# A change to a kernel

A Trainium2 kernel in Tile. Each change is traced through the code before it is run; then its result is given, and at the end why.

## The reference

~~~python
import math
import jax, jax.numpy as jnp
from jax import lax
import numpy as np
D_MODEL = 1024
BATCH = 1
SEQ = 1024
DEPTH = 1
GRID_W = 64
N_HEADS_A = 8
HEAD_DIM = 64
W_ATTN = N_HEADS_A * HEAD_DIM
WIN_H = 8
WIN_W = 16
N_BLOCKS_B = 8
BLOCK_W = 64
W_LRU = N_BLOCKS_B * BLOCK_W
CONV_W = 4
C_LRU = 8.0
SPLITS = (W_ATTN, W_ATTN, W_ATTN, W_ATTN, W_LRU, W_LRU, D_MODEL, D_MODEL)
D_IN = sum(SPLITS)
ALPHA = (2 * DEPTH) ** 0.25
BETA = (8 * DEPTH) ** -0.25
LN_EPS = 1e-5
kernel_name = "hybrid_natten_rglru_deepnorm_encoder"
def layer_norm(x, g, b):
    xf = x.astype(jnp.float32)
    mu = jnp.mean(xf, axis=-1, keepdims=True)
    var = jnp.mean(jnp.square(xf - mu), axis=-1, keepdims=True)
    y = (xf - mu) * lax.rsqrt(var + LN_EPS)
    return (y * g.astype(jnp.float32) + b.astype(jnp.float32)).astype(x.dtype)
def neighbourhood_attention(q, k, v, rpb):
    B, S, H, Dh = q.shape
    rows = S // GRID_W
    kh = min(WIN_H, rows)
    r = jnp.arange(rows)
    c = jnp.arange(GRID_W)
    rs = jnp.clip(r - kh // 2, 0, rows - kh)
    cs = jnp.clip(c - WIN_W // 2, 0, GRID_W - WIN_W)
    key_r = rs[:, None] + jnp.arange(kh)[None, :]
    key_c = cs[:, None] + jnp.arange(WIN_W)[None, :]
    dr = key_r - r[:, None] + (WIN_H - 1)
    dc = key_c - c[:, None] + (WIN_W - 1)
    n_keys = kh * WIN_W
    scale = Dh ** -0.5
    q_rows = (q * scale).reshape(B, rows, GRID_W, H, Dh).transpose(1, 0, 2, 3, 4)
    def row_fn(args):
        q_row, kr, drr = args
        idx = (kr[None, :, None] * GRID_W + key_c[:, None, :]).reshape(GRID_W, n_keys)
        k_g = k[:, idx]
        v_g = v[:, idx]
        bias = rpb[:, drr[:, None, None], dc[None, :, :]]
        bias = bias.transpose(0, 2, 1, 3).reshape(H, GRID_W, n_keys).astype(jnp.float32)
        s = jnp.einsum('bqhd,bqnhd->bhqn', q_row, k_g).astype(jnp.float32) + bias[None]
        p = jax.nn.softmax(s, axis=-1).astype(v.dtype)
        return jnp.einsum('bhqn,bqnhd->bqhd', p, v_g)
    o = lax.map(row_fn, (q_rows, key_r, dr))
    return o.transpose(1, 0, 2, 3, 4).reshape(B, S, H * Dh)
def centred_depthwise_conv(u, w, b):
    S = u.shape[1]
    left = CONV_W // 2
    up = jnp.pad(u, ((0, 0), (left, CONV_W - 1 - left), (0, 0)))
    out = sum(up[:, j:j + S] * w[j] for j in range(CONV_W))
    return out + b
def _lin_combine(e1, e2):
    a1, b1 = e1
    a2, b2 = e2
    return a1 * a2, a2 * b1 + b2
def rg_lru(x, w_gate, b_gate, lam, reverse):
    B, S, W = x.shape
    xb = x.reshape(B, S, N_BLOCKS_B, BLOCK_W)
    g = jnp.einsum('bsnd,gnde->gbsne', xb, w_gate) + b_gate[:, None, None]
    g = jax.nn.sigmoid(g.astype(jnp.float32)).reshape(2, B, S, W)
    r_gate, i_gate = g[0], g[1]
    log_a = -C_LRU * jax.nn.softplus(-lam.astype(jnp.float32)) * r_gate
    a = jnp.exp(log_a)
    mult = jnp.sqrt(-jnp.expm1(2.0 * log_a))
    first = S - 1 if reverse else 0
    pos = jnp.arange(S)[None, :, None]
    mult = jnp.where(pos == first, 1.0, mult)
    bx = mult * i_gate * x.astype(jnp.float32)
    _, h = lax.associative_scan(_lin_combine, (a, bx), axis=1, reverse=reverse)
    return h.astype(x.dtype)
def hybrid_layer(x, w_in, rpb, conv_w, conv_b, gate_w, gate_b, lam, w_ba, w_bb, b_merge, w_out, ln_g, ln_b):
    B, S, D = x.shape
    proj = x @ w_in
    offs = list(np.cumsum(SPLITS)[:-1])
    q, k, v, z_a, u, z_b, g_a, g_b = jnp.split(proj, offs, axis=-1)
    hs = (B, S, N_HEADS_A, HEAD_DIM)
    attn = neighbourhood_attention(q.reshape(hs), k.reshape(hs), v.reshape(hs), rpb)
    y_a = attn * jax.nn.silu(z_a)
    u = centred_depthwise_conv(u, conv_w, conv_b)
    h = rg_lru(u, gate_w[0], gate_b[0], lam[0], False) + rg_lru(u, gate_w[1], gate_b[1], lam[1], True)
    y_b = h * jax.nn.silu(z_b)
    m = jax.nn.sigmoid(g_a + b_merge[0]) * (y_a @ w_ba) + jax.nn.sigmoid(g_b + b_merge[1]) * (y_b @ w_bb)
    out = m @ w_out
    return layer_norm(ALPHA * x + out, ln_g, ln_b)
def setup_inputs(seed: int = 0) -> dict:
    key = jax.random.key(seed)
    ks = jax.random.split(key, 16)
    f32 = jnp.float32
    D = D_MODEL
    x = jax.random.normal(ks[0], (BATCH, SEQ, D), f32)
    emb_ln_g = 1.0 + 0.01 * jax.random.normal(ks[1], (D,), f32)
    emb_ln_b = 0.01 * jax.random.normal(ks[2], (D,), f32)
    w_in = jax.random.normal(ks[3], (DEPTH, D, D_IN), f32) * D ** -0.5
    rpb = 0.1 * jax.random.normal(ks[4], (DEPTH, N_HEADS_A, 2 * WIN_H - 1, 2 * WIN_W - 1), f32)
    conv_w = jax.random.normal(ks[5], (DEPTH, CONV_W, W_LRU), f32) * CONV_W ** -0.5
    conv_b = 0.01 * jax.random.normal(ks[6], (DEPTH, W_LRU), f32)
    lru_gate_w = jax.random.normal(ks[7], (DEPTH, 2, 2, N_BLOCKS_B, BLOCK_W, BLOCK_W), f32) * BLOCK_W ** -0.5
    lru_gate_b = 0.01 * jax.random.normal(ks[8], (DEPTH, 2, 2, N_BLOCKS_B, BLOCK_W), f32)
    a_c = jax.random.uniform(ks[9], (DEPTH, 2, W_LRU), f32, 0.9, 0.999)
    a_base = a_c ** (1.0 / C_LRU)
    lru_lambda = jnp.log(a_base) - jnp.log1p(-a_base)
    w_branch_attn = jax.random.normal(ks[10], (DEPTH, W_ATTN, D), f32) * (W_ATTN ** -0.5) * BETA
    w_branch_lru = jax.random.normal(ks[11], (DEPTH, W_LRU, D), f32) * (W_LRU ** -0.5) * BETA
    b_merge = 0.01 * jax.random.normal(ks[12], (DEPTH, 2, D), f32)
    w_out = jax.random.normal(ks[13], (DEPTH, D, D), f32) * (D ** -0.5) * BETA
    ln_g = 1.0 + 0.01 * jax.random.normal(ks[14], (DEPTH, D), f32)
    ln_b = 0.01 * jax.random.normal(ks[15], (DEPTH, D), f32)
    return {"x": x, "emb_ln_g": emb_ln_g, "emb_ln_b": emb_ln_b, "w_in": w_in, "rpb": rpb,
            "conv_w": conv_w, "conv_b": conv_b, "lru_gate_w": lru_gate_w, "lru_gate_b": lru_gate_b,
            "lru_lambda": lru_lambda, "w_branch_attn": w_branch_attn, "w_branch_lru": w_branch_lru,
            "b_merge": b_merge, "w_out": w_out, "ln_g": ln_g, "ln_b": ln_b}
def reference(x, emb_ln_g, emb_ln_b, w_in, rpb, conv_w, conv_b, lru_gate_w, lru_gate_b, lru_lambda,
              w_branch_attn, w_branch_lru, b_merge, w_out, ln_g, ln_b):
    h = layer_norm(x, emb_ln_g, emb_ln_b)
    for l in range(DEPTH):
        h = hybrid_layer(h, w_in[l], rpb[l], conv_w[l], conv_b[l], lru_gate_w[l], lru_gate_b[l],
                         lru_lambda[l], w_branch_attn[l], w_branch_lru[l], b_merge[l], w_out[l],
                         ln_g[l], ln_b[l])
    return h
_drawn_inputs = setup_inputs
def setup_inputs(seed=0):
    import zlib
    import numpy as np
    out = dict(_drawn_inputs(seed))
    spreads = {}
    factors = {'emb_ln_g': 5.257,
     'emb_ln_b': 4.091,
     'rpb': 8.0,
     'conv_b': 5.943,
     'lru_gate_b': 64.0,
     'w_branch_attn': 3.997,
     'b_merge': 35.963,
     'ln_g': 33.115,
     'ln_b': 32.956}
    for name, (base, spread) in spreads.items():
        noise = np.random.default_rng([zlib.crc32(name.encode()), seed]).standard_normal(out[name].shape)
        drawn = base * np.exp(spread * noise) if base else spread * noise
        out[name] = __import__('jax').numpy.asarray(drawn.astype(out[name].dtype))
    for name, factor in factors.items():
        out[name] = (out[name] * factor).astype(out[name].dtype)
    return out
~~~

## The kernel

This version passes the check below. Parts that the changes do not touch are left out, as marked.

~~~python
import itertools
import math
from contextlib import ExitStack
import concourse.bass as bass
import concourse.tile as tile
from concourse import mybir
from concourse._compat import with_exitstack
from concourse.masks import make_identity
F32 = mybir.dt.float32
F32R = mybir.dt.float32r
AF = mybir.ActivationFunctionType
ALU = mybir.AluOpType
P = 128
S = 1024
D = 1024
NK = D // P
H = 8
DH = 64
GR, GC = 16, 64
NT = S // P
HALF = 512
ALPHA = 2.0 ** 0.25
EPS = 1e-5
TWICE = 4.0
C_LRU = 8.0
N_PAIR = 17
WARM = 18, 4, 6
CONV_AT = (14, 31, 52, 73)
# ... lines 29 to 35 stand in the diff
BLOCKS = (1, 0, 6, 4, 3, 2, 5, 7)
SCORES = (0, 1, 2, 5, 6, 7, 3, 4)
PV_LAG = 3
FILL = (16, 20, 20, 20, 20, 20, 20, 20, 12)
BIAS_W = 7 * P
SM_CW, SM_CB, SM_GB, SM_LAM, SM_BM, SM_LN, SM_N = 0, 16, 20, 36, 44, 60, 76
HALVES = ((slice(0, 64), slice(64, P)), (slice(64, P), slice(0, 64)))
TILES = [(slice(0, GR), slice(8 * i, 8 * i + 8)) for i in range(NT)]
def near(t):
    return range(max(t - 1, 0), min(t + 2, NT))
def tiled(ap, n):
    return ap[:, n * HALF:(n + 1) * HALF].rearrange("p (j r c) -> p j r c", r=GR, c=8)
def gridded(ap, n):
    return ap.rearrange("p (r j c) -> p j r c", r=GR, c=8)[:, 4 * n:4 * n + 4]
@with_exitstack
def encoder_kernel(ctx, tc, x, xt, gb1, gb, w_qk, w_v, w_s, w_ba, w_bb, w_gate, smalls, bias, w_out, out):
    nc = tc.nc
    V, A, G, PE, SP = nc.vector, nc.scalar, nc.gpsimd, nc.tensor, nc.sync
# ... lines 54 to 58 left out
    dram = tc.alloc_tile_pool(name="dram", bufs=1, space=bass.MemoryType.DRAM)
# ... lines 60 to 65 left out
    places = itertools.chain((0, 1, 2, 3, 0, 1, 3, 0, 3, 2, 1, 3, 2, 0, 1), itertools.cycle((2, 3, 0, 1)))
# ... lines 67 to 72 left out
    h_d = dram.tile([NT, P, D], F32, name="h_d")
    v_d = dram.tile([4, P, NT, 4 * DH], F32, name="v_d")
    q_d = dram.tile([H // 2, P, 2, S], F32, name="q_d")
    k_d = dram.tile([H // 2, P, 2, S], F32, name="k_d")
    rs_d = dram.tile([H, NT, P], F32, name="rs_d")
# ... lines 78 to 89 left out
    kept = cst.tile([P, 8], F32, name="kept")
# ... lines 91 to 93 left out
    def pair(pl, shape, name, **kw):
        return [pl.tile(shape, F32R, name=f"{name}_{c}", **({**kw, "tag": kw["tag"] + c} if "tag" in kw else kw))
# ... lines 96 to 103 left out
    def mm3(o, ops, quantum=None, first=True, last=True):
        prods = [p for (lh, ll), (rh, rl) in ops for p in ((lh, rh), (ll, rh), (lh, rl))]
        for i, (a, b) in enumerate(prods):
# ... lines 107 to 110 left out
    def run(gen):
        for _ in gen:
            pass
    OPS = ("a11", "a12", "s2", "s1", "s3", "s4", "a22")
    INTO = dict(s2="a11", s3="a11", a22="a11", s4="s1")
    wpl = pool("wpl", "right")
    ln = pool("ln", "right")
    order = tc.manual_schedule(engines={V.engine, A.engine, G.engine, SP.engine})
    order.__enter__()
    v_tags = [f"w{o}{c}" for o in OPS for c in "hl"] + ["a11", "a22"]
    wv = [[wsp.tile([P, HALF], F32R, tag=t, bufs=2 if t == "a22" else 1, name=f"wv{c}{k}")
           for k, t in enumerate(v_tags[8 * c:8 * c + 8])] for c in range(2)]
# ... lines 123 to 126 left out
    zero = wsp.tile([P, P], mybir.dt.bfloat16, tag="a21", name="zero")
# ... lines 128 to 130 left out
    def qk_load(m):
        qk_s[m] = wpl.tile([P, NK, P], F32, tag="ws", bufs=1, name=f"wqk{m}_s")
        SP.dma_start(qk_s[m][:], w_qk[m])
# ... lines 134 to 136 left out
    def qk_lo(m):
        hi, lo = qk_w[m]
        lo_of(G, lo[:], qk_s.pop(m)[:], hi[:])
# ... lines 140 to 143 left out
    def load_x(i):
        xs[i] = ln.tile([P, D], F32, tag="x", bufs=5, name=f"x{i}")
        if i < 2:
            for sl in halves:
                SP.dma_start(xs[i][:, sl], x[i][:, sl])
        else:
            SP.dma_start(xs[i][:], x[i])
    def load_wv(c):
        for part in ((0,), (1,)) if c == 0 else ((0, 1),):
            k = 2 * (c % 2) + part[0]
            SP.dma_start(wvs[c // 2][:, k:k + len(part), :], w_v[c][:, part[0]:part[-1] + 1])
    def wv_hi(k):
        A.copy(wv[0][k][:], wvs[k // 4][:, k % 4, :])
    def wv_lo(k):
        lo_of(G, wv[1][k][:], wvs[k // 4][:, k % 4, :], wv[0][k][:])
    def warm_up(n):
        for _ in range(n):
            PE.matmul(clock[:, :P], zero[:], zero[:], start=True, stop=True)
    gps = [[psg.tile([P, HALF], F32, name=f"gps{z}{c}") for c in range(2)] for z in range(2)]
    halves = [slice(c * HALF, (c + 1) * HALF) for c in range(2)]
    def gb_spread(z, c):
        for k in range(4):
            r = 8 * z + 4 * c + k
            PE.transpose(gps[z][c][:, k * P:(k + 1) * P], gb_col[:, r:r + 1].to_broadcast([P, P]), ident[:])
    def gb_copy(z, c):
        A.copy(gb_t[z][c][:], gps[z][c][:])
    def ln_stats(i):
# ... lines 171 to 174 left out
        for c in range(2):
            V.bn_stats(st[:, 6 * c:6 * c + 6], xs[i][:, halves[c]])
        V.bn_aggr(mv[:], st[:].rearrange("p (c s) -> p c s", c=2))
        V.tensor_scalar(ve[:, 0:1], mv[:, 1:2], EPS, -0.5, ALU.add, ALU.mult)
    def ln_root(i):
        st, mv, sd, ve = sts[i]
        A.activation(sd, mv[:, 1:2], AF.Sqrt, bias=eps_t[:])
# ... lines 182 to 189 left out
    def ln_v(i, c):
        z, (st, mv, sd, ve), sl = xs[i], sts[i], halves[c]
# ... lines 192 to 195 left out
    def ln_scale(i):
# ... lines 197 to 199 left out
        A.activation(z[:], z[:], AF.Identity, bias=ve[:, 2:3], scale=sd)
    def ln_g(i):
        z = xs[i]
        for c in range(2):
            for w, op in enumerate((ALU.mult, ALU.add)):
                G.tensor_tensor(z[:, halves[c]], z[:, halves[c]], gb_t[w][c][:], op)
    def keep(i):
        SP.dma_start(h_d[i], xs[i][:])
    xts, bcs, bcp, both_xt = {}, {}, {}, [None]
    def load_xt(i):
# ... lines 210 to 213 left out
        SP.dma_start(xts[i], xt[i - 4])
# ... lines 215 to 217 left out
    def sts_rest(i):
        ln_rstd(i)
        st, mv, sd, ve = sts[i]
        V.tensor_scalar(kept[:, 2 * i - 8:2 * i - 7], mv[:, 0:1], -1.0, sd, ALU.mult, ALU.mult)
        V.tensor_copy(kept[:, 2 * i - 7:2 * i - 6], sd)
    def spread(i):
        bcp[i] = pst.tile([P, HALF], F32, tag="bank", name=f"bcp{i}")
        for z, col in enumerate((sts[i][1][:, 0:1], sts[i][2])):
            PE.transpose(bcp[i][:, z * P:(z + 1) * P], col.to_broadcast([P, P]), ident[:])
    def centred(i):
        bcs[i] = wsp.tile([P, 2, P], F32, tag=f"s{i - 3}", name=f"bc{i}")
        A.copy(bcs[i][:], bcp[i][:, :2 * P].rearrange("p (z t) -> p z t", z=2))
        for kk in range(2):
            t = xts[i][:, 4 * kk:4 * kk + 4, :]
            for z, op in enumerate((ALU.subtract, ALU.mult)):
                G.tensor_tensor(t, t, bcs[i][:, z:z + 1, :].to_broadcast([P, 4, P]), op)
    def affine(i):
        for k in range(NK):
            g, b = (sm[:, SM_LN + 8 * z + k:SM_LN + 8 * z + k + 1] for z in range(2))
            A.activation(xts[i][:, k, :], xts[i][:, k, :], AF.Identity, bias=b, scale=g)
# ... lines 238 to 244 left out
    def turn(i, kk):
        tp = tps[i, kk] = bank(f"tp{i}_{kk}")
# ... lines 247 to 249 left out
    def ti(i):
        return slice((i % 4) * P, (i % 4 + 1) * P)
# ... lines 252 to 260 left out
    def f(t, i):
        return t[:, :, ti(i)].bitcast(F32)
    def t_full(i):
        tag = ("a22", "a21", "a12", "a22")[i - 4]
        tt[i, 3] = wsp.tile([P, 4, P], F32, tag=tag, bufs=2 if tag == "a22" else 1, name=f"t3_{i}")[:]
# ... lines 266 to 268 left out
        u0, u1 = xts[i][:, 0:4, :], xts[i][:, 4:8, :]
        V.tensor_tensor(t1, u0, f(B11[0], i), ALU.subtract)
        V.tensor_tensor(t1, t1, f(B11[1], i), ALU.subtract)
        V.tensor_tensor(t2, u1, t1, ALU.subtract)
        V.tensor_tensor(t3, u1, u0, ALU.subtract)
# ... lines 274 to 280 left out
    def t_lo(i, *cs):
        for c in cs:
            lo_of(G, Ts[c][1][:, :, ti(i)], tt[i, c], Ts[c][0][:, :, ti(i)])
    vos, vn = {}, {}
    def v_part(i, kind, ks):
        if i not in vos:
            vos[i], vn[i] = bank(f"v{i}"), 0
        for k in ks:
            a = blocks[k // 4][i // 4][kind == "a"][:, k % 4, ti(i)]
            PE.matmul(vos[i][:], a, wv[kind == "w"][k][:], start=vn[i] == 0, stop=vn[i] == 23)
            vn[i] += 1
    outs = {}
    def v_hi(i):
        vs = outs["v", i] = ln.tile([P, H, 2, DH], F32R, tag="vs", bufs=2, name=f"vs{i}")
        A.copy(vs[:, :, 0, :], vos[i][:].rearrange("p (h d) -> p h d", d=DH))
    def v_lo(i):
        vs = outs["v", i]
        lo_of(V, vs[:, :, 1, :], vos.pop(i)[:].rearrange("p (h d) -> p h d", d=DH), vs[:, :, 0, :])
    def v_store(i):
        SP.dma_start(v_d[:, :, i, :].rearrange("h p c -> p h c"),
                     outs.pop(("v", i))[:].rearrange("p (h e) z d -> p h (e z d)", e=2).bitcast(F32))
    qos = {}
    def q_part(m, n, cols=slice(0, HALF)):
        if (m, n) not in qos:
            qos[m, n] = bank(f"q{m}_{n}")
        run(mm3(qos[m, n][:, cols], [([t[:, 4 * kk + k, :] for t in qk_w[m]], [t[:, k, cols] for t in blocks[kk][n]])
                                     for kk in range(2) for k in range(4)]))
    def q_hi(m, n):
        qs = outs["q", m, n] = ln.tile([P, 2, HALF], F32R, tag="vs", bufs=2, name=f"q{m}{n}")
        A.activation(qs[:, 0, :], qos[m, n][:], AF.Copy, scale=0.125)
# ... lines 311 to 313 left out
    def q_store(m, n):
        qs = outs.pop(("q", m, n))
        SP.dma_start(q_d[m][:, :, halves[n]], qs[:].bitcast(F32))
    s_a, s_w = {}, {}
    def s_load(p, *names):
        for z, o in enumerate(names if p < N_PAIR else ()):
            if p:
                t = wsp.tile([P, 4, P], F32, tag=o, bufs=2 if o == "a22" else 1, name=f"{o}_{p}f")[:]
            else:
                if z == 0 and o == "a11":
                    both = wpl.tile([P, 2, 4, P], F32, tag="ws", bufs=1, name="a11_0f")[:]
                elif z == 0:
                    both = both_xt[0][:, 1].rearrange("p (z k) f -> p z k f", z=2)
                t = both[:, z]
            SP.dma_start(t, w_s[p, ("a11", "a21", "a12", "a22").index(o)])
            s_a[p, o] = t
    def s_sum(p, *names):
        for o in names if p < N_PAIR else ():
            a, b, op = dict(s1=("a21", "a22", ALU.add), s2=("s1", "a11", ALU.subtract),
                            s3=("a11", "a21", ALU.subtract), s4=("a12", "s2", ALU.subtract))[o]
            t = s_a[p, o] = wsp.tile([P, 4, P], F32, tag=o, name=f"{o}_{p}f")[:]
            V.tensor_tensor(t, s_a[p, a], s_a[p, b], op)
    def s_hi(p, o):
        if p < N_PAIR:
            s_w[p, o] = pair(wsp, [P, 4, P], f"w{o}_{p}", tag="w" + o)
            (G.tensor_copy if p and o in HI_POOL else A.copy)(s_w[p, o][0][:], s_a[p, o])
    def s_lo(p, o):
        if p < N_PAIR:
            hi, lo = s_w[p, o]
            lo_of(G if p and o in LO_POOL else V, lo[:], s_a[p, o], hi[:])
    K0, K1, KS, BOTH = range(4), range(4, 8), range(8), range(2)
    A.dma_start(gb_row[:], gb1.rearrange("o z (r f) -> (o z r) f", f=P))
# ... lines 346 to 355 left out
    SP.dma_start(sm[:], smalls)
# ... lines 357 to 368 left out
    for ks in (slice(0, 2), slice(2, 4)):
# ... lines 370 to 372 left out
    v_part(0, "h", (0, 1))
    v_part(0, "w", (0,))
# ... lines 375 to 388 left out
    for k in KS[1:]:
        wv_lo(k)
    v_part(0, "h", (2,))
    v_part(0, "a", (0, 1, 2))
    v_part(0, "h", (3,))
    v_part(0, "w", (1,))
    v_part(0, "a", (3,))
    v_part(0, "h", (4,))
    v_part(0, "w", (2,))
    v_part(0, "h", (5,))
    v_part(0, "a", (4, 5))
    v_part(0, "w", (3,))
    v_part(0, "h", (6,))
    v_part(0, "a", (6,))
    v_part(0, "h", (7,))
# ... lines 404 to 412 left out
    v_part(0, "a", (7,))
    v_part(0, "w", (4, 5))
    v_part(1, "h", K0)
    turn(1, 1)
    turn_hi(1, 1)
    v_part(0, "w", (6,))
# ... lines 419 to 421 left out
    for z in BOTH:
        gb_copy(z, 0)
    v_part(1, "w", K0)
    ln_scale(2)
    for z in BOTH:
# ... lines 427 to 429 left out
    v_part(1, "h", K1)
    v_part(0, "w", (7,))
    v_hi(0)
    v_part(1, "a", KS)
    v_part(1, "w", K1)
    ln_sums(3)
    q_part(0, 0, slice(0, 256))
    ln_v(3, 0)
    ln_v(3, 1)
    v_hi(1)
# ... lines 440 to 449 left out
    def tile_lo(i):
        for kk in BOTH:
# ... lines 452 to 458 left out
    v_lo(0)
    v_store(0)
# ... lines 461 to 465 left out
    v_lo(1)
    v_store(1)
# ... lines 468 to 470 left out
    v_part(2, "h", KS)
# ... lines 472 to 475 left out
    for kind in "wa":
        v_part(2, kind, KS)
    stats_t(6)
    v_hi(2)
    v_part(3, "h", KS)
    spread(5)
    centred(5)
    v_lo(2)
    v_store(2)
    v_part(3, "w", KS)
# ... lines 486 to 489 left out
    v_part(3, "a", KS)
    lows_t(4)
    t_full(4)
    v_hi(3)
    v_lo(3)
    v_store(3)
    q_part(0, 0, slice(256, HALF))
    spread(7)
    centred(7)
    affine(5)
    q_hi(0, 0)
    t_places(1, 2, 3)
    t_hi(4, 2, 1, 3)
    t_lo(4, 2, 1, 3)
    q_lo(0, 0)
    q_store(0, 0)
    lows_t(5)
    t_full(5)
    q_part(1, 0)
    affine(6)
    q_hi(1, 0)
    q_lo(1, 0)
    q_store(1, 0)
    t_hi(5, 2, 1, 3)
# ... lines 514 to 552 stand in the diff
    q_part(0, 1)
    for o in OPS[3:5]:
        s_hi(0, o)
        s_lo(0, o)
    q_hi(0, 1)
    q_lo(0, 1)
    q_store(0, 1)
    s_load(1, "a22")
    q_part(1, 1)
    for o in OPS[5:]:
        s_hi(0, o)
        s_lo(0, o)
    t_places(4)
    T1, T2, T3, T4 = (Ts[c] for c in (1, 2, 3, 4))
    t_last(4)
    q_hi(1, 1)
    t_hi(4, 4)
    t_last(5)
# ... lines 571 to 582 left out
    ev = pool("ev", "right")
    lru = pool("lru", "right")
    sp = lru.tile([P, 8], F32, name="sp")
    nsp = lru.tile([P, 8], F32, name="nsp")
    t0, t1, t2 = (lru.tile([P, 8], F32, name=f"sp{c}") for c in range(3))
# ... lines 588 to 612 left out
    def take_u(m0):
        for m in (m0, m0 + 1):
            up = lru.tile([P, S + 3], F32, tag="up", bufs=2, name=f"up{m}")
# ... lines 616 to 626 left out
    def take_zg(dst, m0, name, col=None):
        def consume(mi, n, add, o, c=None):
# ... lines 629 to 631 left out
            z = ev.tile([P, HALF], F32, tag="z", bufs=5, name=f"{name}{m0}{mi}{n}")
            def squash():
                bias = {} if col is None else dict(bias=smh[:, col + m0 + mi:col + m0 + mi + 1])
                A.activation(z[:], c[:], AF.Tanh, scale=0.5, **bias)
            def store():
                if col is None:
                    V.scalar_tensor_tensor(z[:], z[:], 1.0, c[:], ALU.add, ALU.mult)
                SP.dma_start(dst[m0 + mi][:, n * HALF:(n + 1) * HALF], z[:])
            return [squash, store]
        return consume
    def take_q():
        def consume(mi, n, add, o, c=None):
# ... lines 644 to 646 left out
            t = lru.tile([P, 2, HALF], F32R, tag=("us0", "r", "i", "us1")[2 * mi + n], name=f"q2{mi}{n}")
            def high():
                A.activation(t[:, 0, :], c[:], AF.Copy, scale=0.125)
            def store():
                V.scalar_tensor_tensor(t[:, 1, :], c[:], 0.125, t[:, 0, :].bitcast(F32), ALU.mult, ALU.subtract)
                SP.dma_start(q_d[2 + mi][:, :, halves[n]], t[:].bitcast(F32))
            return [high, store]
        return consume
    def take_k(m0):
        def consume(mi, n, add, o, c=None):
# ... lines 657 to 659 left out
            tag, w = ("uc", S) if (mi, n) == (1, 1) else ("up", S + 3)
            t = lru.tile([P, w], F32R, tag=tag, bufs=2, name=f"k{m0}{mi}{n}")
# ... lines 662 to 664 left out
            def store():
                lo_of(V, lo, c[:], hi)
                SP.dma_start(k_d[m0 + mi][:, :, halves[n]], t[:, :S].rearrange("p (z f) -> p z f", z=2).bitcast(F32))
            return [high, store]
        return consume
    todo = {}
    def at(slot, pos, f):
        todo.setdefault((slot, pos), []).append(f)
    def conv_stage(t, slot):
        cw = SM_CW + 4 * t
        def begin():
            uc = lru.tile([P, S], F32, tag="uc", bufs=2, name=f"uc{t}")
            gs = ev.tile([P, 4, P], F32, tag="z", bufs=5, name=f"gw{t}")
            SP.dma_start(gs[:], w_gate[t])
            ucs[t] = [uc, [None, None], None, gs]
            A.activation(uc[:], ups[t][:, 0:S], AF.Identity, bias=sm[:, SM_CB + t:SM_CB + t + 1], scale=sm[:, cw:cw + 1])
        def tap(j):
            uc = ucs[t][0]
            V.scalar_tensor_tensor(uc[:], ups[t][:, j:j + S], sm[:, cw + j:cw + j + 1], uc[:], ALU.mult, ALU.add)
        def split(b):
            uc, us = ucs[t][:2]
            own, other = HALVES[b]
            us[b] = lru.tile([P, S], F32R, tag=f"us{b}", name=f"us{t}_{b}")
            A.copy(us[b][own], uc[own])
        def split_lo(b):
            uc, us = ucs[t][:2]
            own, other = HALVES[b]
            lo_of(V, us[b][other], uc[own], us[b][own])
        def weights():
            gw = ucs[t][2] = pair(lru, [P, 4, P], f"gw{t}", tag="gw")
            A.copy(gw[0][:], ucs[t][3][:])
        def weights_lo():
            hi, lo = ucs[t][2]
            lo_of(G, lo[:], ucs[t][3][:], hi[:])
        at(slot, 1, begin)
        for j in range(1, 4):
            at(slot + j, 1, lambda j=j: tap(j))
        at(slot + 2, 1, weights)
        at(slot + 3, 1, weights_lo)
        at(slot + 5, 1, lambda: split(0))
        at(slot + 6, 0, lambda: split_lo(0))
        at(slot + 6, 1, lambda: split(1))
        at(slot + 7, 0, lambda: split_lo(1))
    def gate_stage(t, d, slot):
        g = {}
        def gates(b):
            uc, us, gw, _ = ucs[t]
            if b == 0:
                for c in "ria":
                    g[c] = lru.tile([P, S], F32, tag=c, name=f"{c}{t}_{d}")
            o = psd.tile([P, 2, HALF], F32, tag="gates", name=f"g{t}{d}{b}")
            for n in range(2):
                for z, w in enumerate(gw):
                    PE.matmul(o[:, n, :], w[:, 2 * d + b, :], us[b][:, n * HALF:(n + 1) * HALF], start=z == 0, stop=z == 1)
            g["o"] = o[:].rearrange("p n f -> p (n f)")
        def sigmoid(b, c):
# ... lines 721 to 723 left out
            A.activation(g[c][own], g["o"][src], AF.Sigmoid, bias=sm[src, col:col + 1])
        def gated_input():
            G.tensor_tensor(g["i"][:], g["i"][:], ucs[t][0][:], ALU.mult)
        def decay():
            A.activation(g["a"][:], g["r"][:], AF.Exp, scale=nsp[:, d * 4 + t:d * 4 + t + 1])
        def growth():
            w = g["w"] = lru.tile([P, S], F32, tag="wh", bufs=2, name=f"w{t}_{d}")
            A.activation(w[:], g["r"][:], AF.Tanh, scale=sp[:, d * 4 + t:d * 4 + t + 1])
# ... lines 732 to 739 left out
        def inputs():
            first = S - 1 if d else 0
            V.memset(g["w"][:, first:first + 1], 1.0)
            G.tensor_tensor(g["w"][:], g["i"][:], g["w"][:], ALU.mult)
# ... lines 744 to 749 left out
        def fetch():
            for n in range(2):
                zs = g["out", n] = ev.tile([P, HALF], F32, tag="z", bufs=5, name=f"zs{t}_{n}")
                SP.dma_start(zs[:], zb_d[t][:, n * HALF:(n + 1) * HALF])
        def total():
            V.tensor_tensor(hsum[t][:], g["w"][:], hsum[t][:], ALU.add)
        def gated(n):
            zs = g["out", n]
            V.tensor_tensor(tiled(zs[:], 0), gridded(hsum[t][:], n), tiled(zs[:], 0), ALU.mult)
            SP.dma_start(yb_d[t][:, n * HALF:(n + 1) * HALF], zs[:])
        for b in range(2):
            at(slot + 2 * b, 1, lambda b=b: gates(b))
            for c in "ri":
                at(slot + 2 * b + 1, 1, lambda b=b, c=c: sigmoid(b, c))
        at(slot + 4, 0, gated_input)
        at(slot + 4, 1, decay)
        at(slot + 5, 1, growth)
        at(slot + 6, 1, square)
        at(slot + 7, 1, left)
        at(slot + 8, 1, root)
        at(slot + 9, 0, tables)
        at(slot + 9, 0, inputs)
        at(slot + 10, 1, scan)
        if d:
            at(slot + 10, 1, fetch)
            at(slot + 11, 1, total)
            for n in range(2):
                at(slot + 12 + n, 0, lambda n=n: gated(n))
    late, b_w, heads = {}, {}, {}
    def late_pools():
        lru.release()
# ... lines 781 to 784 left out
    def yb_load(t):
        SP.dma_start(late["yb"][1][:, t, :].bitcast(F32), yb_d[t])
# ... lines 787 to 792 left out
    def b_load(which, j):
        if j < NK:
            st = b_w[which, j] = ev.tile([P, 4, P], F32, tag="z", bufs=5, name=f"wb{which}{j}")
            SP.dma_start(st[:], (w_ba, w_bb)[which][j])
    def b_split(which, j, eng=None):
        if j < NK:
# ... lines 799 to 802 left out
            else:
                G.tensor_copy(hi[:], st[:])
            lo_of(G, lo[:], st[:], hi[:])
    def head_pool():
        for _ in range(2):
# ... lines 808 to 812 left out
    def load_q(h):
        hd = late["hd" if h % 2 else "hd0"]
        q = hd.tile([P, S], F32R, tag="qs", name=f"qs{h}")
        bt = hd.tile([P, BIAS_W], F32, tag="bias", name=f"bias{h}")
        SP.dma_start(q[:].bitcast(F32), q_d[h // 2][HALVES[h % 2][0]].rearrange("p z s -> (p z) s"))
        SP.dma_start(bt[:], bias[h])
        heads[h] = q, bt
    def load_k(h):
        k = late["hd"].tile([P, 2, S], F32R, tag="ks", bufs=2, name=f"ks{h}")
        SP.dma_start(k[:].rearrange("p z s -> p (z s)").bitcast(F32),
                     k_d[h // 2][HALVES[h % 2][0]].rearrange("p z s -> p (z s)").unsqueeze(1).to_broadcast([DH, 2, 2 * S]))
        heads[h] = heads[h][0], k, heads[h][1]
    def load_head(h):
        if h < H:
            load_q(h)
            load_k(h)
    def gates_a(j):
        return lambda: take_zg(ga_d, 2 * j, "ga", 0)
    def gates_b(j):
        return lambda: take_zg(gb_d, 2 * j, "gb", 8)
# ... lines 833 to 863 stand in the diff
    for t, slot in enumerate(CONV_AT):
        conv_stage(t, slot)
    for n, slot in enumerate(GATE_AT):
        gate_stage(n // 2, n % 2, slot)
    at(LATE_AT[0], 1, late_pools)
    at(LATE_AT[0] + 1, 1, lambda: b_load(1, 1))
    at(LATE_AT[0] + 2, 1, lambda: b_split(1, 0))
    at(LATE_AT[0] + 7, 1, lambda: b_split(1, 1))
    for t, slot in enumerate(LATE_AT[1:]):
        at(slot, 1, lambda t=t: yb_load(t))
        at(slot + 2, 1, lambda t=t: yb_hi(t))
        at(slot + 3, 0, lambda t=t: yb_lo(t))
    at(HEAD_AT, 1, head_pool)
    at(HEAD_AT, 1, lambda: load_k(0))
    at(HEAD_AT, 1, lambda: load_head(1))
    at(HEAD_AT - 3, 1, head_start)
    RHS = dict(a11=B11, s2=T2, s3=T3, s1=T1, a12=B21, a22=T4, s4=B22)
    ue, ub, takers = {}, {}, {}
    def evacuate(p, k):
# ... lines 883 to 885 left out
        def u(c):
            ue[c] = ev.tile([P, HALF], F32, tag=f"u{c}", name=f"u{c}_{p}")
            return ue[c][:]
        x = bk["a11"]
        if k == 0:
            A.copy(u(1), x[:])
        elif k == 1:
            return take(0, 0, ue[1], bk["a12"])
        elif k == 2:
            A.copy(u(2), x[:])
        elif k == 3:
            A.copy(u(3), bk["s1"][:])
        elif k == 4:
            return take(1, 1, ue[3], x, **({} if p in U_PAIRS else dict(c=bank(f"c22_{p}"))))
        elif k == 5:
            return take(0, 1, ue[2], bk["s1"])
# ... lines 902 to 904 left out
    def product(p, k):
        o = OPS[k]
        into = INTO.get(o, o)
        if into == o:
            ub[p][o] = bank(f"{o}_{p}")
        run(mm3(ub[p][into][:], [([t[:, c, :] for t in s_w[p, o]], [t[:, c, :] for t in RHS[o]]) for c in range(4)],
                first=into == o, last=o in ("a12", "s4", "a22")))
    mt = {}
    def g_load(which, j, n, **kw):
        if j < NK:
            g = mt[which, j, n] = ev.tile([P, HALF], F32, name=f"g{which}{j}{n}", **(kw or dict(tag="z", bufs=5)))
            SP.dma_start(g[:], (ga_d, gb_d)[which][j][:, n * HALF:(n + 1) * HALF])
    def b_group(which, j, n, y, o, ks=range(4)):
        yield from mm3(o[:], [([t[:, k, :] for t in b_w[which, j]], [t[k, n][:] if which == 0 else t[:, k, halves[n]] for t in y])
                              for k in ks],
                       quantum=1, first=ks[0] == 0, last=ks[-1] == 3)
    def b_gate(which, j, n, o):
        sl = slice(n * HALF, (n + 1) * HALF)
# ... lines 923 to 944 left out
    for slot in range(7 * N_PAIR + 4):
# ... lines 946 to 952 left out
        for f in todo.pop((slot, 0), ()):
# ... lines 954 to 958 left out
        if p < N_PAIR:
            product(p, k)
# ... lines 961 to 965 left out
        if k < 4:
            s_sum(p + 1, ("s1", "s2", "s3", "s4")[k])
        elif k == 4:
            s_load(p + 2, "a11", "a21", "a12", "a22")
        for f in todo.pop((slot, 1), ()):
# ... lines 971 to 973 left out
    assert not todo
# ... lines 975 to 979 left out
    ya = [{(k, n): yap.tile([P, HALF], F32R, tag=f"y{z}{k}{n}", name=f"ya{z}{k}{n}") for k in range(4) for n in BOTH}
          for z in BOTH]
    at0 = pool("at0")
    acc = [pst.tile([P, HALF], F32, tag=f"acc{g}", name=f"acc{g}") for g in range(2)]
    probs = [[at0.tile([P, P * len(near(t))], F32, name=f"p{z}_{t}") for t in range(NT)] for z in range(2)]
    vvs, sums, scs, tps, pts, attns, rsb, gates = {}, {}, {}, {}, {}, {}, {}, {}
    def load_v(hp):
        if hp < 4:
            vvs[hp] = at0.tile([P, NT, 2, 2 * DH], F32R, tag="vv", bufs=2, name=f"vv{hp}")
            SP.dma_start(vvs[hp][:].rearrange("p b e c -> p b (e c)").bitcast(F32), v_d[hp])
    def score(h, t):
        q, k, _ = heads[h]
        keys = slice(near(t).start * P, near(t).stop * P)
        o = scs[h, t] = pst.tile([P, HALF], F32, tag="s", bufs=2, name=f"s{h}_{t}")
        for z in range(2):
            PE.matmul(o[:, :P * len(near(t))], q[:, t * P:(t + 1) * P], k[:, z, keys], start=z == 0, stop=z == 1)
    def biased(h, t):
        w = P * len(near(t))
        b0 = 0 if t == 0 else 5 * P if t == NT - 1 else 2 * P
        if h not in sums:
            sums[h] = [at0.tile([P, NT], F32, tag=f"sum{c}", bufs=2, name=f"sum{c}{h}") for c in "ms"]
        o = scs.pop((h, t))
        s = scs[h, t] = at0.tile([P, 3 * P], F32, tag="sc", bufs=2, name=f"sc{h}_{t}")
        V.tensor_tensor_reduce(s[:, :w], o[:, :w], heads[h][2][:, b0:b0 + w], -1.0, 3.0e38, ALU.add, ALU.min,
                               accum_out=sums[h][0][:, t:t + 1])
    def exped(h, t):
        w = P * len(near(t))
        A.activation(probs[h % 2][t][:], scs.pop((h, t))[:, :w], AF.Exp, bias=sums[h][0][:, t:t + 1], scale=-1.0,
                     accum_out=sums[h][1][:, t:t + 1])
    def turned(h, b):
        tp = tps[h, b] = pst.tile([P, HALF], F32, tag="tp", bufs=2, name=f"pt{h}_{b}")
        for n, t in enumerate(near(b)):
            z = near(t).index(b)
            PE.transpose(tp[:, n * P:(n + 1) * P], probs[h % 2][t][:, z * P:(z + 1) * P], ident[:])
    def span(b):
        return slice(0, P * len(near(b)))
    def turned_hi(h, b):
        pt = pts[h, b] = pair(at0, [P, 3 * P], f"pt{h}_{b}", tag="pt", bufs=5)
        A.copy(pt[0][:, span(b)], tps[h, b][:, :P * len(near(b))])
    def turned_lo(h, b):
        pt = pts[h, b]
        lo_of(V, pt[1][:, span(b)], tps.pop((h, b))[:, :P * len(near(b))], pt[0][:, span(b)])
    def values(h, b):
        lo, hi = P * near(b).start, P * near(b).stop
        for z, pt in enumerate(pts[h, b]):
            for n in ((1,) if b > 4 else (0,) if b < 3 or b == 4 else BOTH):
                cut(h, b, n, z, pt, max(lo, n * HALF), min(hi, (n + 1) * HALF))
            if b == 3:
                cut(h, 4, 1, z, pts[h, 4][z], HALF, HALF + 256)
        for c in (() if b == 4 else (3, 4) if b == 3 else (b,)):
            del pts[h, c]
    def cut(h, b, n, z, pt, lo, hi):
        a = lo - P * near(b).start
# ... lines 1033 to 1039 stand in the diff
        if hp not in attns:
            attns[hp] = at0.tile([P, S], F32, tag="attn", name=f"attn{hp}")
        V.tensor_tensor(attns[hp][64 * e:64 * e + 64, g * HALF:(g + 1) * HALF], acc[g][0:64, :], rsb["t", g][0:64], ALU.add)
    def sums_inverted(h):
        V.reciprocal(sums[h][1][:], sums[h][1][:])
    def sums_turned(h, tp):
        sums[h].append(tp)
        PE.transpose(tp[0:NT, 3 * P:], sums[h][1][:], ident[:])
    def sums_out(h):
        r = at0.tile([NT, P], F32, tag="rs", bufs=2, name=f"rs{h}")
        A.copy(r[:], sums[h][2][0:NT, 3 * P:])
        SP.dma_start(rs_d[h], r[:])
    def sums_in(h):
        hp, e = divmod(h, 2)
        if e == 0:
            rsb[hp] = at0.tile([P, S], F32, tag="rsb", name=f"rsb{hp}")
        row = rs_d[h].rearrange("t q -> (t q)").rearrange("(o f) -> o f", o=1)
        SP.dma_start(rsb[hp][64 * e:64 * e + 64, :], row.broadcast_to([64, S]))
    def load_za(hp):
        gates[hp] = at0.tile([P, S], F32, tag="za", name=f"za{hp}")
        SP.dma_start(gates[hp][:], za_d[hp])
    def gate(hp, n):
        G.tensor_tensor(gates[hp][:, halves[n]], gates[hp][:, halves[n]], rsb[hp][:, halves[n]], ALU.mult)
    def gated(h, n):
        hp = h // 2
        at_, (hi, lo) = attns[hp][:, halves[n]], [t[hp, n][:] for t in ya]
        G.tensor_tensor(at_, at_, gates[hp][:, halves[n]], ALU.mult)
        G.tensor_copy(hi, at_)
        lo_of(G, lo, at_, hi)
    def last_half(g):
        h, hp = H - 1, H // 2 - 1
        def product(n):
            at_ = attns[hp][:, halves[n]]
            V.tensor_tensor(at_, at_, gates[hp][:, halves[n]], ALU.mult)
            A.copy(ya[0][hp, n][:], at_)
        def low(n):
            lo_of(V, ya[1][hp, n][:], attns[hp][:, halves[n]], ya[0][hp, n][:])
# ... lines 1077 to 1082 stand in the diff
            after = (1, j + 1) if j + 1 < NK else (0, 0)
            if j > 1:
                b_load(*after)
            for n in range(2):
                g_load(1, j + 1, n)
                o = pst.tile([P, HALF], F32, tag="mb", bufs=2, name=f"mb1{j}{n}")
                yield from b_group(1, j, n, yb, o)
                pending.append(lambda j=j, n=n, o=o: b_gate(1, j, n, o))
                if n == 0:
# ... lines 1092 to 1097 stand in the diff
        before, b = divmod(unit - 1, NT)
        pv, pb = divmod(unit - PV_LAG, NT)
        if -1 <= before < H - 1:
            biased(before + 1, SCORES[b])
        if 0 <= before < H:
            turned_lo(before, BLOCKS[b])
        if 0 <= h < H:
            turned(h, BLOCKS[c])
            if c == 3:
                sums_turned(h, tps[h, BLOCKS[c]])
        if 0 <= pv < H:
            values(pv, BLOCKS[pb])
            if pb in (5, 7) and pv < H - 1:
                for d, f in enumerate((finish_a, finish_v) + ((gated,) if pv % 2 else ())):
                    todo.setdefault(unit + d + 1, []).append(lambda f=f, pv=pv, g=pb // 7: f(pv, g))
            elif pb in (5, 7):
                for d, f in enumerate(last_half(pb // 7)):
                    todo.setdefault(unit + d + 1, []).append(f)
# ... lines 1116 to 1126 left out
        for f in todo.pop(unit, ()):
# ... lines 1128 to 1142 left out
        want = sum(FILL[:h + 1]) + FILL[min(h + 1, H)] * (c + 1) // NT
        while filled < want and next(fill, True) is None:
            filled += 1
        if unit == H * NT:
# ... lines 1147 to 1150 left out
            def w_load(o, c):
                k, n = ("b11", "b12", "b21", "b22").index(o) // 2 * 4 + c, int(o[2]) - 1
                t = raw[o, c] = wop.tile([P, HALF], F32, tag=f"{o}{c}", name=f"w{o}_{c}")
                SP.dma_start(t[:], w_out[k * P:(k + 1) * P, halves[n]])
            b_load(0, 1)
            for n in range(2):
                g_load(0, 0, n, **(dict(tag="u3", bufs=1) if n else {}))
# ... lines 1158 to 1163 left out
    def job(slot, f, *args):
        jobs.setdefault(slot, []).append(lambda: f(*args))
# ... lines 1166 to 1169 left out
    def place(key, pl, tag, kind=F32R, **kw):
        return pl.tile([P, HALF], kind, tag=tag, name="".join(map(str, key)), **kw)
# ... lines 1172 to 1185 left out
    def split(slot):
        j, n = divmod(slot, 2)
        c, o, m = j % 4, got[slot], late["m", j, n]
        if n == 0:
            name = ("a11", "a12")[j // 4]
            high(name, c, o[:], ap, f"{name}h{c}")
            A.copy(m[:], o[:])
        elif j >= 4:
            high("a22", c, o[:], late["mp"], f"m{j}1")
    def split_lo(slot):
        j, n = divmod(slot, 2)
        c = j % 4
        if j < 4 and n:
            t = raw["s3", c] = place(("s3", c), ap, f"s3l{c}", F32)
            minus(t[:], late["m", c, 0][:], late["m", c, 1][:], G)
            return
        name = (("a11",), ("a12", "a22"))[j // 4][n]
        if name == "a12":
            low(name, c, late["m", j, 0][:], ap, f"{name}l{c}", G)
        else:
            low(name, c, got[slot][:], ap, f"{name}l{c}")
    def second(c, o):
        V.tensor_tensor(late["m", c, 1][:], late["m", c, 1][:], o[:], ALU.add)
        minus(o[:], o[:], raw["s3", c][:])
        high("s2", c, o[:], late["mp"], f"m{c}0")
    def fourth(c, o):
        low("s2", c, o[:], ap, f"s2l{c}")
        minus(o[:], late["m", c + 4, 0][:], o[:])
        high("s4", c, o[:], late["mp"], f"m{c + 4}0")
    def fourth_lo(c, o):
        low("s4", c, o[:], wop, f"s4l{c}")
    b_split(0, 1, A)
    for unit in range(H * NT + PV_LAG, H * NT + PV_LAG + 3):
        for f in todo.pop(unit, ()):
            f()
    assert not todo
    for slot in range(16):
        j, n = divmod(slot, 2)
        if slot > 1:
            jobs.setdefault(slot + 1, [])[:0] = [lambda s=slot: merge(s), lambda s=slot: split(s)]
# ... lines 1226 to 1230 left out
    def t1(c):
        t = raw["t1", c] = place(("t1", c), wop, f"t1{c}", F32)
        minus(t[:], raw["b12", c][:], raw["b11", c][:], G)
    def t2(c):
        t = raw["t2", c] = place(("t2", c), yap, f"y0{c}1", F32)
        minus(t[:], raw["b22", c][:], raw["t1", c][:], G)
    def t3(c):
        t = raw["t3", c] = raw["b12", c]
        minus(t[:], raw["b22", c][:], t[:], G)
# ... lines 1240 to 1245 left out
    def w_low(o, c, full, *home):
        homes[o, c] = spare.pop()
        spare.append(home)
        low(o, c, full[:], *homes[o, c], G)
    def z_load(p, r, n, pl, tag, **kw):
        z = zs[p, r, n] = pl.tile([P, HALF], F32, tag=tag, name=f"z{p}{r}{n}", **kw)
        SP.dma_start(z[:], h_d[p + 4 * r][:, halves[n]])
    def gb_load(c, n):
        t = gbs[c, n] = late["wb"].tile([P, HALF], F32, tag="wb" + "hl"[c], bufs=2, name=f"gb{c}{n}")
        SP.dma_start(t[:], gb[n][:, c, :])
    zs, gbs = {}, {}
    for c in range(4):
# ... lines 1258 to 1266 left out
        jobs[16].insert(c, lambda c=c: low("b21", c, raw["b21", c][:], yap, f"y1{c}1", G))
        job(16 + c, lambda c: z_load(c, 0, 0, ev, "z", bufs=5), c)
# ... lines 1269 to 1273 left out
        job(18 + c, lambda c: high("s1", c, late["m", c, 1][:], yap, f"y0{c}0"), c)
        job(19 + c, lambda c: w_high("t1", c, ev, *((f"u{c + 1}",) if c < 3 else ("z",)), **({} if c < 3 else dict(bufs=5))), c)
        job(20 + c, lambda c: w_low("s1", c, late["m", c, 1], late["mp"], f"m{c}1"), c)
# ... lines 1277 to 1283 left out
        job(25 + c, lambda c: high("s3", c, raw["s3", c][:], ap, f"s3h{c}"), c)
        job(27 + c, lambda c: low("s3", c, raw["s3", c][:], *((ap, f"s3l{c - 1}") if c else (wop, "spare3"))), c)
# ... lines 1286 to 1293 left out
    def seen(p, r, n, src):
        pieces = [slice(0, 256), slice(256, HALF)] if (p, r) == (3, 1) else [slice(0, HALF)]
# ... lines 1296 to 1298 left out
        for c, part in enumerate(pieces):
            c += n * len(pieces)
            V.bn_stats(st[:, 6 * c:6 * c + 6], src[:, part])
    def newton(mv, name, other, eng=V):
        sd, ve = small(f"sd{name}", 1, "sd", 2), small(f"ve{name}", 3, "ve", 2)
        A.activation(sd[:], mv[:, 1:2], AF.Sqrt, bias=eps_z[:])
        if eng is A:
            A.activation(ve[:, 0:1], mv[:, 1:2], AF.Identity, bias=eps_h[:], scale=-0.5)
            A.activation(ve[:, 2:3], mv[:, 0:1], AF.Copy, scale=-1.0)
# ... lines 1308 to 1315 left out
        for _ in other:
# ... lines 1317 to 1322 left out
    late_pieces = slice(0, 256), slice(256, HALF)
    def last_piece(c):
        part, o = late_pieces[c], late["y", c]
        V.tensor_tensor(banksW[3][:, part], zs[3, 1, 0][:, part], o[:, :256], ALU.add)
        for _ in range(3):
            yield
        V.bn_stats(stats[3, 1][:, 6 * c:6 * c + 6], banksW[3][:, part])
    def finished(p, r):
        mv = mean_var(p, r)
        sd, ve = newton(mv, f"{p}{r}", last_piece(0) if (p, r) == (2, 1) else iter(()), A)
        A.activation(ve[:, 1:2], ve[:, 2:3], AF.Copy, scale=sd[:])
        def normal(dst, n, part=slice(0, HALF)):
            A.activation(dst[:, part], zs[p, r, n][:, part], AF.Identity, bias=ve[:, 1:2], scale=sd[:])
        def scaled_on(n, *ops, part=slice(0, HALF)):
            z = zs[p, r, n][:, part]
            for c in ops:
                G.tensor_tensor(z, z, gbs[c, n][:, part], (ALU.mult, ALU.add)[c])
        def stored(n):
            SP.dma_start(out[p + 4 * r][:, halves[n]], zs[p, r, n][:])
        if (p, r) == (2, 1):
# ... lines 1343 to 1347 left out
            def right_half():
                normal(zs[p, r, 1], 1, slice(0, 384))
                normal(banksW[p], 1, slice(384, HALF))
                scaled_on(1, 0, 1, part=slice(0, 384))
            def right_rest():
                finish(p, r, slice(384, HALF))
# ... lines 1354 to 1364 left out
    def finish(p, r, part=slice(0, HALF)):
# ... lines 1366 to 1368 left out
    def finished_in_bank(p, r):
        finish(p, r)
        z = zs[p, r, 1]
        SP.dma_start(out[p + 4 * r][:, halves[1]], z[:])
    for (p, r), slot in IN_BANK.items():
# ... lines 1374 to 1400 left out
    FIRST = [("a11", "b11"), ("a12", "b21"), ("s2", "t2")]
    REST = [("s1", 0), ("s1", 1), ("s4", 0), ("s4", 1), ("s1", 2), ("s3", 0), ("s4", 2), ("a22", 0), ("s1", 3), ("s3", 1),
# ... lines 1403 to 1405 left out
    EVAC = dict(a11=first, a12=upper_left, s2=lambda p: begun(zs[p, 0, 1], banksX[p]),
                s1=lambda p: begun(zs[p, 1, 1], banksW[p]), s4=upper_right, s3=lower_right, a22=lower_left)
    for n, (a, b, p) in enumerate(plan[:-1]):
        jobs.setdefault(17 + n, []).insert(0, lambda a=a, p=p: EVAC[a](p))
    def o_product(a, b, p, o, cols=slice(0, HALF), **kw):
        rows = slice(p * P, (p + 1) * P)
# ... lines 1412 to 1416 left out
    for slot in range(16 + len(plan)):
# ... lines 1418 to 1489 left out
def kernel(**inputs):
# ... lines 1491 to 1513 left out
    bias = np.full((H, P, BIAS_W), -1e30, f)
# ... lines 1515 to 1535 left out
    for name, a in args.items():
        a = np.ascontiguousarray(a)
        arrays[f"in_{name}_dram"] = a
        aps.append(nc.dram_tensor(f"in_{name}_dram", a.shape, mybir.dt.from_np(a.dtype), kind="ExternalInput").ap())
# ... lines 1540 to 1546 left out
    for i, (rows, cols) in enumerate(TILES):
        res[rows, cols] = got[i].reshape(rows.stop - rows.start, cols.stop - cols.start, D)
    return res.reshape(1, S, D)
~~~

## The check

Each version is built for the chip and then run in the instruction-level simulator with its race detector on. The run must end, and the outputs must be finite and agree with the reference within bounds. A version can fail by a data race, a semaphore race, a deadlock, NaN or inf, wrong values, a read of memory that it has not written, or a refusal by the build. The simulator fills memory that was never written with NaN and refuses most reads of bytes that still belong to an earlier tile. Tile gives a tile its slot at its first write; tiles of one tag take their slots in the order in which the code first writes them, while other ready work may be reordered; a deadlock over slots is found when the kernel is built. The race detector takes semaphore waits and drains, with what follows from them, as order. Queue order serves between TensorE's matmuls and transposes, except in the row-tile case below; on another engine it does not order a compute instruction's write after an earlier compute instruction's read, whatever the distance. It also counts as data races, when nothing orders them, two engines on one PSUM bank and 32-partition quadrant, reads included; two matmuls from different row tiles of one tiling mode into one bank and quadrant; and two Pool instructions in which different Q7 cores both read or both write the same 16 partitions, the cores being counted from each operand's start partition. A wait on an engine's compute instruction covers its earlier compute instructions. Most reads of SBUF or PSUM bytes last written under another tensor's name are refused, padding included.

## Change 1, to the kernel above

~~~diff
--- before.py
+++ after.py
@@ -29,7 +29,7 @@
 GATE_AT = (21, 31, 42, 52, 63, 73, 84, 94)
 LATE_AT = (109, 109, 110, 111, 112)
 HEAD_AT = 116
-HERE_AT = 1
+HERE_AT = 1, 8
 LO_POOL = ("a11", "a22")
 HI_POOL = ("a12", "s2", "s1", "s3", "s4")
 U_PAIRS = (1, 6)
@@ -514,39 +514,39 @@
     t_lo(5, 2, 1, 3)
     lows_t(6)
     t_full(6)
+    s_load(0, "a11", "a12")
     for kind in "hwa":
         v_part(4, kind, KS)
     affine(7)
     v_hi(4)
     t_hi(6, 2, 1, 3)
     t_lo(6, 2, 1, 3)
+    s_load(0, "a21", "a22")
     v_lo(4)
     v_store(4)
+    for kind in "hwa":
+        v_part(5, kind, KS)
     lows_t(7)
     t_full(7)
-    for kind in "hwa":
-        v_part(5, kind, KS)
-    s_load(0, "a11", "a12")
+    v_hi(5)
+    v_lo(5)
+    s_load(1, "a21")
+    v_store(5)
     t_hi(7, 2, 1, 3)
     t_lo(7, 2, 1, 3)
-    v_hi(5)
-    v_lo(5)
-    v_store(5)
-    s_load(0, "a21", "a22")
-    s_load(1, "a21")
     for kind in "hwa":
         v_part(6, kind, KS)
+    s_sum(0, "s1", "s2", "s3", "s4")
     v_hi(6)
     v_lo(6)
+    s_load(1, "a12")
     v_store(6)
-    s_load(1, "a12")
-    s_sum(0, "s1", "s2", "s3", "s4")
     for kind in "hwa":
         v_part(7, kind, KS)
     v_hi(7)
     v_lo(7)
+    s_load(1, "a11")
     v_store(7)
-    s_load(1, "a11")
     for o in OPS[:3]:
         s_hi(0, o)
         s_lo(0, o)
@@ -833,31 +833,6 @@
     takes = [take_q, lambda: take_u(0), lambda: take_zg(zb_d, 0, "zb"), lambda: take_zg(za_d, 0, "za"), gates_a(0), gates_a(1),
              lambda: take_u(2), gates_b(0), lambda: take_zg(zb_d, 2, "zb"), gates_a(2), gates_b(1),
              lambda: take_k(0), gates_a(3), lambda: take_k(2), lambda: take_zg(za_d, 2, "za"), gates_b(2), gates_b(3)]
-    ln_row, hw = [], {}
-    def ln_rows():
-        for z in range(2):
-            t = lru.tile([P, D], F32, tag="wh", bufs=2, name=f"ln_row{z}")
-            SP.dma_start(t[:], gb1[:, z].broadcast_to([P, D]))
-            ln_row.append(t)
-    def tokens_in(i):
-        hw[i] = lru.tile([P, D], F32, name=f"hw{i}", **(dict(tag="uc", bufs=2) if i % 2 else dict(tag="a")))
-        SP.dma_start(hw[i][:], x[i])
-    def tokens_scaled(i):
-        n = 2 * i - 8
-        A.activation(hw[i][:], hw[i][:], AF.Identity, bias=kept[:, n:n + 1], scale=kept[:, n + 1:n + 2])
-    def tokens_gained(i, z, c):
-        t = hw[i][:, halves[c]]
-        G.tensor_tensor(t, t, ln_row[z][:, halves[c]], (ALU.mult, ALU.add)[z])
-    def tokens_out(i):
-        SP.dma_start(h_d[i], hw[i][:])
-    at(HERE_AT, 1, ln_rows)
-    for i in range(4, NT):
-        slot = HERE_AT + 4 * (i - 4)
-        at(slot, 1, lambda i=i: tokens_in(i))
-        at(slot + 2, 1, lambda i=i: tokens_scaled(i))
-        for n, (c, z) in enumerate(itertools.product(BOTH, BOTH)):
-            at(slot + 3 + n, 1, lambda i=i, z=z, c=c: tokens_gained(i, z, c))
-        at(slot + 7, 1, lambda i=i: tokens_out(i))
     rates = decay_rates()
     for slot in range(8, 14):
         at(slot, 1, lambda: next(rates))
@@ -1033,7 +1008,7 @@
         PE.matmul(acc[n][:, lo - n * HALF:hi - n * HALF], vvs[h // 2][:, b, h % 2, :], pt[:, a:a + hi - lo],
                   start=b in (1, 6) and z == 0, stop=z == 1 and b == (2, 7)[n])
     def finish_a(h, g):
-        rsb["t", g] = ev.tile([P, HALF], F32, tag=f"u{1 + g}", name=f"pvt{h}_{g}")
+        rsb["t", g] = ev.tile([P, HALF], F32, tag="u1", name=f"pvt{h}_{g}")
         A.copy(rsb["t", g][0:64], acc[g][64:128, :])
     def finish_v(h, g):
         hp, e = divmod(h, 2)
@@ -1077,6 +1052,25 @@
         if g == 0:
             return [lambda: finish_a(h, 0), lambda: finish_v(h, 0)]
         return [lambda: (finish_a(h, 1), product(0)), lambda: (finish_v(h, 1), low(0)), lambda: (product(1), low(1))]
+    rows, hw = {}, {}
+    def columns(m):
+        return slice(256 * (m // 2), 256 * (m // 2) + 256)
+    def tokens_in(m):
+        if m % 2 == 0:
+            rows[m // 2] = ev.tile([P, 2, 256], F32, tag="u3", name=f"ln_row{m // 2}")
+            SP.dma_start(rows[m // 2][:], gb1[:, :, columns(m)].broadcast_to([P, 2, 256]))
+        hw[m] = ev.tile([P, 2, 256], F32, tag="u2", name=f"hw{m}")
+        for z in range(2):
+            SP.dma_start(hw[m][:, z], x[4 + 2 * (m % 2) + z][:, columns(m)])
+    def tokens_scaled(m):
+        for z in range(2):
+            n = 4 * (m % 2) + 2 * z
+            A.activation(hw[m][:, z], hw[m][:, z], AF.Identity, bias=kept[:, n:n + 1], scale=kept[:, n + 1:n + 2])
+    def tokens_gained(m, z):
+        G.tensor_tensor(hw[m][:], hw[m][:], rows[m // 2][:, z:z + 1].to_broadcast([P, 2, 256]), (ALU.mult, ALU.add)[z])
+    def tokens_out(m):
+        for z in range(2):
+            SP.dma_start(h_d[4 + 2 * (m % 2) + z][:, columns(m)], hw[m][:, z])
     pending = []
     def filler():
         for j in range(1, NK):
@@ -1092,6 +1086,10 @@
                     pending.append(lambda after=after: b_split(*after))
     fill, filled = filler(), 0
     todo.clear()
+    for m in range(8):
+        for d, f in ((0, tokens_in), (3, tokens_scaled), (4, lambda m: tokens_gained(m, 0)),
+                     (5, lambda m: tokens_gained(m, 1)), (6, tokens_out)):
+            todo.setdefault(HERE_AT[0] + HERE_AT[1] * m + d, []).append(lambda f=f, m=m: f(m))
     load_v(0)
     for unit in range(-NT, H * NT + PV_LAG):
         h, c = divmod(unit, NT)
~~~

### Trace

1. The hunks in order.
 - `HERE_AT` goes from `1` to `1, 8`.
 - In the first phase, `s_load(0, ...)`, `v_part(5)`, `v_hi(5)`/`v_lo(5)`, `s_sum(0)` and the `s_load(1, ...)` calls of `a21`, `a12` and `a11` move earlier. Tiles touched: wpl tag `ws`, `both_xt[0][:, 1]`, wsp tags `a21`, `a12`, `a11`, `s1` to `s4`, ln tag `vs`.
 - The `ln_rows`/`tokens_*` code in the product phase goes. It used lru tags `wh`, `uc`, `a`.
 - `finish_a` takes tag `u1` for both g, where it had `u1` and `u2`.
 - New `tokens_*` functions use ev tags `u2` and `u3`.
 - `todo` is filled for units 1 to 63 of the attention loop.

2. PSUM order in hunk 2. Is the bank sequence altered? `bank()` is called by `v_part` for v4, v5, v6, v7, then q0_1, q1_1. `lows_t(7)`, `t_full(7)` print no bank call in the visible part; lines 238 to 244 and 266 to 268 are hidden. Assuming they claim none, the sequence from `places` is unchanged, and each new bank waits for an evacuation that precedes it in the text.

3. Ring `vs`, bufs=2. The writes run v_hi(4), v_hi(5), v_hi(6), v_hi(7), q_hi(0,1). v_hi(5) needs v_store(3), which is earlier; v_hi(6) needs v_store(4); v_hi(7) needs v_store(5). Every store stays ahead of the write that reuses its slot, so there is no slot cycle.

4. SP order. `s_load(0, "a11", "a12")` now precedes `v_store(4)`. It takes the `ws` slot after the qk weights. Those are read by `qk_lo(m)` on Pool, and `q_part(1, 0)`, already printed above, needs `qk_w[1]`. No later q_part before the product phase uses m above 1, so the slot's readers lie behind.

5. `s_load(1, "a21")`: the previous holder visible is `t3_5`. `t_hi(5, 2, 1, 3)` and `t_lo(5, 2, 1, 3)` precede it. `t_last(5)` was and stays later, so the relation to it has not changed. `s_load(1, "a12")`: the holder is `t3_6`, with `t_lo(6, 2, 1, 3)` earlier. `s_load(1, "a11")`: v_tags index 14 is `a11`, so wv[1][6] holds it; its last reader is `v_part(7, "w")`, issued before the load. The load sits before `v_store(7)` on SP, but v_part(7) waits for nothing later on SP.

6. `s_load(0, "a21", "a22")` writes `both_xt[0][:, 1]`, now before `t_full(7)`, which reads `xts[7][:, 0:4, :]` and `xts[7][:, 4:8, :]`. Is that half xts[7]? If so the loaded weights would replace tokens before they are read, and F would follow. The assignment sits in lines 210 to 213, which are left out. If the half belongs to 5 or 6, `t_full(6)` already read it, and Tile orders the DMA after those reads. This cannot be closed from the printed lines.

7. `s_sum(0, "s1", "s2", "s3", "s4")` before `v_hi(6)`. s1 needs a21 and a22, s2 needs s1 and a11, s3 needs a11 and a21, s4 needs a12 and s2. All four are loaded for p=0 earlier in the text. Slots `s1` to `s4` were held by bc4 to bc7, whose readers `centred(4)` to `centred(7)` lie before. It closes.

8. Removal in hunk 3. The rings `wh`, `uc`, `a` lose members, with their waits. The remaining tiles follow each other in text order and nobody else visible reads `hw` or `ln_row`. `kept` comes from `cst`, the pool alive for the whole kernel as far as printed, so a later read of it is good.

9. `finish_a` with one slot. For head h, values with pb=5 runs at unit U=8h+8 and pb=7 at U+2. Scheduled are finish_a(h,0) at U+1, finish_v(h,0) at U+2, finish_a(h,1) at U+3, finish_v(h,1) at U+4. finish_v(h,0) runs at U+2 and finish_a(h,1) at U+3, so the V read stands before the new first write. For h=0 these are units 9, 10, 11, 12. For h=7, U=64: finish_a at 65, finish_v at 66, and then `(finish_a(h, 1), product(0))` at 67, run in the trailing loop over 67 to 69. The slot wait is satisfied by an earlier instruction every time.

10. Units of the new jobs: m=0 gives in at 1, scaled 4, gained 5 and 6, out 7. m=1: 9, 12, 13, 14, 15. m=4: 33, 36, 37, 38, 39. m=7: 57, 60, 61, 62, 63. hw[m+1] in `u2` is first written at 9+8m after the out at 7+8m. rows[1] in `u3` is first written at 17, after its predecessor's last read at 14. rows[3] is last read at 62, and `g_load(0, 0, 1)` takes `u3` at unit 64. All keys are below 67, so `assert not todo` holds on their account. Jobs at 19 onward reuse `u1` to `u3` afterwards. Whether hidden lines 923 to 944 use `u2` or `u3` is not printed.

11. Indices. `columns(m)` is 0:256, 256:512, 512:768, 768:1024 for m//2=0 to 3. Tokens 4 + 2·(m%2) + z give 4, 5 for even m and 6, 7 for odd m. All of h_d[4..7] is written. kept column n = 4·(m%2)+2z equals 2i−8: for i=7, 6. `sts_rest` wrote −mean·rstd at 2i−8 and rstd at 2i−7, matching bias and scale.

12. Shapes and legality. `gb1[:, :, columns(m)]` is [1, 2, 256], broadcast to [P, 2, 256], 2 KiB per partition, the size of the other `u` tiles. `rows[m // 2][:, z:z + 1].to_broadcast([P, 2, 256])` has the form used in `centred`. z=0 multiplies by the gain and z=1 adds the bias. Pool touches SBUF only, never PSUM, as the Trainium skill's PSUM page requires; all operands start at partition 0, so each Q7 core keeps its own 16 partitions, as the GPSIMD page states.

13. Dependencies: rows and hw are written whole (both z) before the activation and the Pool reads. The outs precede every visible `z_load`, whose jobs run from slot 16 after the loop, and Tile tracks the DRAM tile. SP may stall at unit 7 for Pool, but Pool's work there waits on ScalarE's `tokens_scaled`, issued earlier, and on earlier SP issues.

14. Names: `rows` in `o_product` is local; `hw` is redefined only here; the lambdas bind f and m.

15. Forecast: no certain fault appears. The riskiest access is the early DMA into `both_xt[0][:, 1]` before `t_full(7)`; its owner is hidden, and if wrong it would show as F. A hidden user of `u2`/`u3` could be a deadlock, less likely. For the visible new accesses, the in/out spacing of `HERE_AT[0] + HERE_AT[1] * m + d` closes the slot questions. A pass is the more probable end.

Verdict before the run: it passes the check (chance of passing: 77 in 100).

### Result

The version passed the check.

## Why change 1 passed

A near version produced NaN or inf:

~~~text
NonfiniteError: h_d_89 has 65536 nan elements, 100%
~~~

From that version to this one:

~~~diff
--- before.py
+++ after.py
@@ -30,5 +30,5 @@
 LATE_AT = (109, 109, 110, 111, 112)
 HEAD_AT = 116
-HERE_AT = 2, 7
+HERE_AT = 1, 8
 LO_POOL = ("a11", "a22")
 HI_POOL = ("a12", "s2", "s1", "s3", "s4")
@@ -1058,7 +1058,7 @@
     def tokens_in(m):
         if m % 2 == 0:
-            rows[m // 2] = ev.tile([P, 2, 256], F32, tag="u0", name=f"ln_row{m // 2}")
+            rows[m // 2] = ev.tile([P, 2, 256], F32, tag="u3", name=f"ln_row{m // 2}")
             SP.dma_start(rows[m // 2][:], gb1[:, :, columns(m)].broadcast_to([P, 2, 256]))
-        hw[m] = ev.tile([P, 2, 256], F32, tag=f"u{2 + m % 2}", name=f"hw{m}")
+        hw[m] = ev.tile([P, 2, 256], F32, tag="u2", name=f"hw{m}")
         for z in range(2):
             SP.dma_start(hw[m][:, z], x[4 + 2 * (m % 2) + z][:, columns(m)])
@@ -1087,4 +1087,8 @@
     fill, filled = filler(), 0
     todo.clear()
+    for m in range(8):
+        for d, f in ((0, tokens_in), (3, tokens_scaled), (4, lambda m: tokens_gained(m, 0)),
+                     (5, lambda m: tokens_gained(m, 1)), (6, tokens_out)):
+            todo.setdefault(HERE_AT[0] + HERE_AT[1] * m + d, []).append(lambda f=f, m=m: f(m))
     load_v(0)
     for unit in range(-NT, H * NT + PV_LAG):
~~~

The change could most easily have broken in filling `h_d[4]` to `h_d[7]`. It deletes the old `tokens_*` jobs of the product phase, which stored those four tiles. The replacement functions do nothing until they are queued. The line that keeps it right stands after `todo.clear()`: `todo.setdefault(HERE_AT[0] + HERE_AT[1] * m + d, [])`, run for eight values of m. They give units 1 to 63, inside the attention loop, so `for f in todo.pop(unit, ())` runs them all. Four column pieces of 256, each for two tiles at either parity of m, fill all 1024 columns of the four tiles, before `z_load` reads them.

The near version lacks exactly that loop in the diff; its other differing lines only alter tags and `HERE_AT`. Its message counts 65536 NaN elements, 100%. That is 128 × 512, likely one `z_load` half of `h_d[p + 4 * r]` with r = 1, since the message names no reader. Nothing had written the tile, and by the stated check the simulator fills such memory with NaN. The deciding rule is code plus message: a store that is defined but not queued leaves the DRAM tile unwritten.

On a chip. No chip run of this version is shown, and a pass in the simulator leaves that open.

The trace in hindsight. Steps 10, 11 and 13 decided it: the jobs' units, full coverage of `h_d[4..7]`, and stores before `z_load`. The trace did not remark that the queueing stands after `todo.clear()`, the point the near version shows.

Step 3 is false: "v_hi(5) needs v_store(3)". The `vs` ring also holds q tiles; in order come vs3, q00, q10, vs4, vs5, so `v_hi(5)` needs `q_store(1, 0)`, also earlier.

Steps 2, 6 and 10 rested on left-out lines. The pass settles step 6's doubt about `both_xt[0][:, 1]` and step 10's about hidden users of `u2` and `u3`, in the simulator. The counts of step 12 hold.

To carry over. When a change moves the stores of a DRAM tile into deferred jobs, check that each job is queued, with no clearing of the queue between that and its run, at a unit the loop reaches before the loads, and that together they cover every byte read later.
